# Gated delta-net and SSD mixer block, prefill plus decode samples

A Trainium2 kernel in Tile, and a series of changes to it. Each change is traced through the code, then its result is given.

Python events tagged with times are sorted and traced, and `tc.manual_schedule` keeps TensorE in that order while Tile places work on the other engines. Phase 1 runs four blocks of 512 tokens. Each block has convolutions and z products in "ip" PSUM tiles, four gated delta-net pairs (a triangular inverse completed in b2_0 to b2_4, then twelve hops through "ch" and "o"), and two SSD groups of four chunks whose first, second and third share the three "bk" slots. Mixer outputs go to `mixd` in DRAM. Phase 2 reads `mixd` back unit by unit for the output projection, while the generator `extra` interleaves the work on the 32 sample rows.

## The inputs

The reference program's inputs, by name, type and shape:

~~~text
x_prompt: float32 [1, 2048, 1024]
x_sample: float32 [8, 4, 1024]
state_ssd_conv: float32 [1, 8, 3, 1536]
state_ssm: float32 [1, 8, 16, 64, 128]
state_gdn_conv: float32 [1, 8, 3, 3072]
state_gdn: float32 [1, 8, 8, 128, 128]
c_prompt: float32 [1, 1024]
c_sample: float32 [8, 1024]
norm_w: float32 [1, 1024]
w_ada: float32 [1, 1024, 3072]
b_ada: float32 [1, 3072]
w_in: float32 [1, 1024, 6688]
ssd_conv_w: float32 [1, 4, 1536]
ssd_conv_b: float32 [1, 1536]
ssd_dt_bias: float32 [1, 16]
ssd_a_log: float32 [1, 16]
ssd_d: float32 [1, 16]
ssd_norm_w: float32 [1, 1024]
gdn_conv_w: float32 [1, 4, 3072]
gdn_dt_bias: float32 [1, 8]
gdn_a_log: float32 [1, 8]
gdn_norm_w: float32 [1, 128]
w_out: float32 [1, 2048, 1024]
final_norm_w: float32 [1024]
~~~

## The kernel

This version passes the check below. Parts that the changes do not touch are left out, as marked.

~~~python
from contextlib import ExitStack, contextmanager
import concourse.bass as bass
import concourse.tile as tile
from concourse import mybir
from concourse._compat import with_exitstack
F32 = mybir.dt.float32
F32R = mybir.dt.float32r
AF = mybir.ActivationFunctionType
ALU = mybir.AluOpType
X = mybir.AxisListType.X
P = 128
DM = 1024
SEQ = 2048
KD = 8
T = 512
NPC = SEQ // T
NC = T // P
NS = 32
SP = 3
NB = 8
PK = 4
NH = 4
EPS = 1e-6
NT = 36
def _bc(ap, shape):
    while len(ap.shape) < len(shape):
        ap = ap.unsqueeze(len(ap.shape))
    return ap.to_broadcast(shape)
# ... lines 29 to 34 left out
):
# ... lines 36 to 38 left out
    def nm(t):
        cnt[0] += 1
        return f"{t}_{cnt[0]}"
    def mk(pool, shape, tag, dt=F32):
        return pool.tile(shape, dt, tag=tag, name=nm(tag))
    const = ctx.enter_context(tc.tile_pool(name="const", bufs=1))
    dram = ctx.enter_context(tc.tile_pool(name="dram", bufs=1, space=bass.MemoryType.DRAM))
    ph1 = ctx.enter_context(ExitStack())
    pools = {}
    def psum_pools(stack, sizes, **kw):
        for tag, n in sizes.items():
            pools[tag] = stack.enter_context(
                tc.tile_pool(name=nm("ps" + tag), bufs=n, space=bass.MemoryType.PSUM, **kw))
    psum_pools(ph1, dict(ip=3, bk=3, ch=1, o=1))
    def psum(tag):
        return pools[tag].tile([P, 512], F32, tag=tag, name=nm("p" + tag))
    mixd = dram.tile([SEQ + NS, 2 * DM], F32, name="mixd")
    gated = dram.tile([9, DM], F32, name="gated")
    zsd = dram.tile([NS, 2 * DM], F32, name="zsd")
    cs = const.tile([P, 360], F32, name="cs")
# ... lines 59 to 66 left out
    vec = const.tile([P, 220], F32, name="vec")
    nc.sync.dma_start(vec[:], vecs)
    nw = vec[:, 0:8]
    bada = vec[:, 8:24]
    mixw = vec[:, 24:40]
    ct = const.tile([P, KD, 9], F32, name="ct")
    nc.sync.dma_start(ct[:], c_t)
    rw = const.tile([P, 64], F32, name="rw")
    nc.sync.dma_start(rw[:], rows.partition_broadcast(P))
    ones = const.tile([P, P], F32, name="ones")
    g.memset(ones[:], 1.0)
    mhalf = const.tile([P, 8], F32, name="mhalf")
    g.memset(mhalf[:], -0.5)
    def rsq(out, in_):
        n = in_.shape[0]
        g.tensor_tensor(out, in_, mhalf[0:n, 0:in_.shape[1]], ALU.pow)
    cw = const.tile([P, NT, 4], F32, name="cw")
    cb = const.tile([P, NT], F32, name="cb")
    v.tensor_scalar(cw[:], vec[:, 40:184].rearrange("p (t k) -> p t k", k=4), 0.5, None, ALU.mult)
    v.tensor_scalar(cb[:], vec[:, 184:220], 0.5, None, ALU.mult)
    v.tensor_scalar(mixw[:, 0:8], mixw[:, 0:8], 0.5, None, ALU.mult)
    gbias = rw[:, 0:24]
    dskip = rw[:, 48:64]
    nega = const.tile([P, 24], F32, name="nega")
    s.activation(nega[:], rw[:, 24:48], AF.Exp)
    v.tensor_scalar(nega[:], nega[:], -1.0, None, ALU.mult)
    mod = const.tile([P, KD, 9], F32, name="mod")
    s1 = const.tile([P, KD, 9], F32, name="s1")
    hw = ph1.enter_context(tc.tile_pool(name="hw", bufs=1))
    wp = ph1.enter_context(tc.tile_pool(name="wp", bufs=NH))
    xr = ph1.enter_context(tc.tile_pool(name="xr", bufs=3))
    keep = ph1.enter_context(tc.tile_pool(name="keep", bufs=1))
    b1 = ph1.enter_context(tc.tile_pool(name="b1", bufs=1))
    b2 = ph1.enter_context(tc.tile_pool(name="b2", bufs=2))
    pt2 = ph1.enter_context(tc.tile_pool(name="pt2", bufs=2))
    b4 = ph1.enter_context(tc.tile_pool(name="b4", bufs=4))
    trp = ph1.enter_context(tc.tile_pool(name="trp", bufs=4))
    cvp = ph1.enter_context(tc.tile_pool(name="cvp", bufs=6))
    events = []
    def at(tau, f):
        events.append((tau, len(events), f))
    marks = {}
    now = [0.0]
    def mark(e, ins):
        marks.setdefault(e, []).append((now[0], ins))
        return ins
# ... lines 113 to 120 left out
    th9 = keep.tile([P, KD, 9], F32, name="th9")
    sc = keep.tile([P, KD, 9], F32, name="sc")
# ... lines 123 to 125 left out
    ADA = ("kT", "vs", "qd", "kd", "A", "U")
# ... lines 127 to 142 left out
    def ada_shift(hb):
        ada_cols(hb, mod[:, hb * 4:hb * 4 + 4, :])
    def ada_scale(hb):
        ks = slice(hb * 4, hb * 4 + 4)
        ada_cols(2 + hb, s1[:, ks, :])
        v.scalar_tensor_tensor(s1[:, ks, :], s1[:, ks, :], 1.0, _bc(nw[:, ks], [P, 4, 9]), ALU.add, ALU.mult)
# ... lines 149 to 164 left out
    hhi = hw.tile([P, KD, T + NS], F32R, name="hhi")
    hlo = hw.tile([P, KD, T + NS], F32R, name="hlo")
    wg2 = keep.tile([P, KD, 64], F32R, name="wg2")
    id2 = keep.tile([64, 32], F32, name="id2")
    for q in (0, 32):
        v.tensor_copy(id2[q:q + 32], ident[q:q + 32, q:q + 32])
    halo = keep.tile([P, NT, 3], F32, name="halo")
    g.memset(halo[:], 0.0)
    sraw = dram.tile([P, NT, NS], F32, name="sraw")
    sg = keep.tile([P, 8, P], F32, name="sg")
    g.memset(sg[:], 0.0)
    hs = keep.tile([P, 2, 512], F32, name="hs")
    g.memset(hs[:], 0.0)
    dtx = keep.tile([P, 8, 64], F32, name="dtx")
    dt2 = keep.tile([P, 8, 64], F32, name="dt2")
    p1x = keep.tile([P, 8, 64], F32, name="p1x")
    p2x = keep.tile([P, 8, 64], F32, name="p2x")
    for t in (dtx, dt2, p1x, p2x):
        g.memset(t[:], 0.0)
    lid = keep.tile([P, 8, 32], F32, name="lid")
# ... lines 185 to 193 left out
    def split(hi, lo, src):
        s.copy(hi, src)
        v.tensor_tensor(lo, src, hi, ALU.subtract)
# ... lines 197 to 203 left out
    def load_wg():
        wg = mk(xr, [P, T], "xin")[:, 0:KD * 32].rearrange("p (k c) -> p k c", k=KD)
        nc.sync.dma_start(wg, w_gate)
        split(wg2[:, :, 0:32], wg2[:, :, 32:64], wg)
    def row_stats(src, n, ss, pool, tag):
        sh = mk(b2, [P, 2], "ssq2")
        xs = []
        for i in range(2):
            xt = mk(pool, [P, T], tag)
            nc.sync.dma_start(xt[0:n], src[:, i * 512:(i + 1) * 512])
            jk = mk(b1, [P, 512], "xsq", mybir.dt.bfloat16)
            s.activation(jk[0:n], xt[0:n], AF.Square, accum_out=sh[0:n, i:i + 1])
            xs.append(xt)
        v.tensor_tensor(ss, sh[0:n, 0:1], sh[0:n, 1:2], ALU.add)
        return xs
    stats = {}
    def stat_tile(p, tt, pool, tag):
        if tt == 0:
            stats[p] = mk(b1, [P, NC], "xss")
        t0 = p * T + tt * P
        row_stats(x_p[t0:t0 + P], P, stats[p][:, tt:tt + 1], pool, tag)
    def stat_row(p):
        r = rstd(stats[p][:], P, 1.0 / DM)
        dg = mk(b2, [P, NC, P], "E")
        for c in range(NC):
            v.tensor_scalar(dg[:, c, :], ident, r[:, c:c + 1], None, ALU.mult)
        pr = psum("bk")
        pe.matmul(pr[:], ones[:], dg[:].rearrange("p c t -> p (c t)"), start=True, stop=True)
        rb = mk(b1, [P, T], "sq")
        s.copy(rb[:], pr[:])
        stats[p] = rb
    xks = {}
    def stat_first():
        pr = psum("bk")
        for k in range(KD):
            xks[k] = xk = (mk(cvp, [P, T], "cv") if k < 6 else mk(b1, [P, T], ("xD", "xdt")[k - 6]))[:]
            nc.sync.dma_start(xk, x_pT[:, k, 0:T])
            sq_ = mk(b2 if k % 2 else b4, [P, NC, P], "LE"[k % 2])[:].rearrange("p c t -> p (c t)")
            s.activation(sq_, xk, AF.Square)
            for c in range(NC):
                pe.matmul(pr[:, c:c + 1], sq_[:, c * P:(c + 1) * P], ones[:, 0:1], start=(k == 0 and c == 0),
                          stop=(k == KD - 1), skip_group_check=True)
        stats[0] = mk(b1, [P, NC], "xss")
        v.tensor_copy(stats[0][:], pr[:, 0:NC])
    def h_load(p, k):
# ... lines 249 to 274 left out
    def gate_set(n, m, raw, tril, allones):
        def t(tag, w=24):
            return mk(b1, [P, w, m], f"g{m}_" + tag)[0:n]
# ... lines 278 to 330 left out
        rd = dram.tile([w24, n], F32, name=nm("rowsd"))
# ... lines 332 to 369 left out
    def gates_s():
        raw = state["raw"]
        for d in gate_set(NS, 1, raw[0:NS, NC:NC + 1, :], tri_s, blk_s):
            if d:
                state["s"] = d
            else:
                yield
        yield
        d = state["s"]
        agb = mk(b1, [P, 24, NB], "gs_agb")[0:NS]
        v.tensor_tensor(agb, _bc(d["ag"][:, :, 0], [NS, 24, NB]), bm_s.unsqueeze(1).to_broadcast([NS, 24, NB]),
                        ALU.mult)
        pc = psum("bk")
        pe.matmul(pc[:, 0:24 * NB], ones[0:NS, :], agb.rearrange("p h b -> p (h b)"), start=True, stop=True)
        et = const.tile([P, 24, NB], F32, name="gs_et")
        s.activation(et[:].rearrange("p h b -> p (h b)"), pc[:, 0:24 * NB], AF.Exp)
        d["et"] = et
        yield
# ... lines 388 to 417 left out
    def halo_terms(t0, n):
        hc = mk(b2, [P, 6, 3], "hc")
        tm = mk(b2, [P, 6, 2], "hct")
        h, w = halo[:, t0:t0 + n, :], cw[:, t0:t0 + n, :]
        g.tensor_tensor(hc[:, 0:n, :], h, _bc(w[:, :, 0], [P, n, 3]), ALU.mult)
        g.tensor_tensor(tm[:, 0:n, :], h[:, :, 1:3], _bc(w[:, :, 1], [P, n, 2]), ALU.mult)
        g.tensor_tensor(hc[:, 0:n, 0:2], hc[:, 0:n, 0:2], tm[:, 0:n, :], ALU.add)
        g.tensor_tensor(tm[:, 0:n, 0:1], h[:, :, 2:3], _bc(w[:, :, 2], [P, n, 1]), ALU.mult)
        g.tensor_tensor(hc[:, 0:n, 0:1], hc[:, 0:n, 0:1], tm[:, 0:n, 0:1], ALU.add)
        return hc
    fills = []
    def fill(tau, parts):
        d = {}
        fills.append((tau, parts, d))
        return d
    def conv_tile(tau, n, p, ci, hc, dst):
        d = fill(tau, [(n, 0, False), (n, 1, False)])
        def mm(pp, hf, cols, i):
            hi, lo = wt[d["i0"] + hf]
            for k in range(4):
                kk = hf * 4 + k
                for a, b in ((hi, hhi), (hi, hlo), (lo, hhi)):
                    pe.matmul(pp, a[:, k, :], b[:, kk, cols], start=(i == 0), stop=(i == 23))
                    i += 1
        def conv(pp, c0, w, u, tail, hcv):
            s.activation(u[:, c0:c0 + w], pp[:, 0:w], AF.Identity, bias=cb[:, ci:ci + 1], scale=cw[:, ci, 3:4])
            for k in range(3):
                dd = 3 - k
                v.scalar_tensor_tensor(u[:, c0 + dd:c0 + w], pp[:, 0:w - dd], cw[:, ci, k:k + 1],
                                       u[:, c0 + dd:c0 + w], ALU.mult, ALU.add)
                if tail is not None:
                    v.scalar_tensor_tensor(u[:, c0:c0 + dd], tail[:, 3 - dd:3], cw[:, ci, k:k + 1],
                                           u[:, c0:c0 + dd], ALU.mult, ALU.add)
            if c0 == 0:
                v.tensor_tensor(u[:, 0:3], u[:, 0:3], hcv, ALU.add)
            if c0 + w == T:
                s.copy(halo[:, ci, :], pp[:, w - 3:w])
            s.activation(pp[:, 0:w], u[:, c0:c0 + w], AF.Tanh)
            mark("DVE", v.scalar_tensor_tensor(u[:, c0:c0 + w], pp[:, 0:w], 1.0, u[:, c0:c0 + w], ALU.add, ALU.mult))
        def q0():
            want(d["i0"])
            d["pp"] = pp = psum("ip")
            if p != SP:
                mm(pp[:], 0, slice(0, T), 0)
                return
            nb = (T + NS) // 2
            mm(pp[:, 0:nb], 0, slice(0, nb), 0)
            mm(pp[:, 0:nb], 1, slice(0, nb), 12)
            d["u"] = u = dst()
            d["tail"] = tail = mk(b2, [P, 3], "tail")
            s.copy(tail[:], pp[:, nb - 3:nb])
            conv(pp, 0, nb, u, None, hc())
        def q1():
            if p != SP:
                want(d["i0"] + 1)
                mm(d["pp"][:], 1, slice(0, T), 12)
                conv(d["pp"], 0, T, dst(), None, hc())
                return
            nb = (T + NS) // 2
            w = T - nb
            pp = psum("ip")
            mm(pp[:, 0:nb], 0, slice(nb, 2 * nb), 0)
            mm(pp[:, 0:nb], 1, slice(nb, 2 * nb), 12)
            sr = mk(b2, [P, NS], "sr")
            s.copy(sr[:], pp[:, w:nb])
            nc.sync.dma_start(sraw[:, ci, :], sr[:])
            conv(pp, nb, w, d["u"], d["tail"], None)
        at(tau, q0)
        at(tau + 1, q1)
    def z_pair(tau, n, p, mcol, done):
        d = fill(tau, [(n, j, True) for j in range(4)])
        def quantum(j):
            want(d["i0"] + j)
            ws = [w[:].rearrange("p (t k) c -> p t k c", t=2) for w in wt[d["i0"] + j]]
            for bk in range(2):
                if j == 0:
                    d[bk] = psum("ip")
                for k in range(2 * j, 2 * j + 2):
                    for i in range(2):
                        c = bk * 2 + i
                        cols = slice(c * P, (c + 1) * P)
                        zmm(d[bk][:, i * 256:(i + 1) * 256], k, cols, ws, i == 0)
            if p == SP:
                if j == 0:
                    d["s"] = psum("bk")
                for k in range(2 * j, 2 * j + 2):
                    zmm(d["s"][0:NS, 0:256], k, slice(T, T + NS), ws, True)
            if j == 3:
                zt = mk(b4, [P, NC, 256], "z")
                for bk in range(2):
                    zf = zt[:, bk * 2:bk * 2 + 2, :].rearrange("p a b -> p (a b)")
                    s.activation(zf, d[bk][:], AF.Tanh, scale=0.5)
                    v.scalar_tensor_tensor(zf, zf, 1.0, d[bk][:], ALU.add, ALU.mult)
                if p == SP:
                    zs_ = mk(trp, [P, T], "tr")[0:NS, 0:256]
                    s.activation(zs_, d["s"][0:NS, 0:256], AF.Tanh, scale=0.5)
                    v.scalar_tensor_tensor(zs_, zs_, 1.0, d["s"][0:NS, 0:256], ALU.add, ALU.mult)
                    nc.sync.dma_start(zsd[:, mcol:mcol + 256], zs_)
                done(zt)
        def zmm(out, k, cols, ws, first):
            for e, (a, b) in enumerate(((hhi, 0), (hhi, 1), (hlo, 0))):
                pe.matmul(out.rearrange("p (t c) -> p t c", t=2), a[:, k, cols], ws[b][:, :, k % 2, :],
                          start=(first and k == 0 and e == 0), stop=(k == KD - 1 and e == 2), skip_group_check=True)
        for j in range(4):
            at(tau + j, lambda j=j: quantum(j))
    def gdn_pair(p, pr, so, zq, e, dch):
        st = dict()
        h0 = 2 * pr
        G = lambda: state[p]
        def pair_tile(tag):
            st[tag] = mk(pt2, [P, 8, P], tag)
            return st[tag]
        def kdst(b):
            if b == 0:
                pair_tile("kT")
            return st["kT"][:, b * 4:b * 4 + 4, :].rearrange("p c t -> p (c t)")
        def tdst(name, b):
            st[name, b] = mk(trp, [P, T], "tr")
            return st[name, b][:]
        def kT(b, c):
            return st["kT"][:, b * 4 + c, :]
        tiles_ = []
        for b, j in ((0, 1), (0, 0), (1, 1), (1, 0), (0, 2), (1, 2)):
            dst = (lambda b=b: kdst(b)) if j == 1 else (lambda b=b, j=j: tdst("qkv"[j], b))
            tiles_.append((zw["g", h0 + b] + j, 3 * (h0 + b) + j, lambda b=b, j=j: st["hc"][:, 3 * b + j, :], dst))
        def get_hc():
            st["hc"] = halo_terms(6 * pr, 6)
        at(so - 1, get_hc)
# ... lines 546 to 644 left out
        def ud_store():
            st["ud"] = ud = dram.tile([4, 8, 32, 32], F32, name=nm("ud"))
            for b in range(4):
                nc.sync.dma_start(ud[b].rearrange("c j i -> j c i"), st["U"][32 * b:32 * b + 32, :, 32 * b:32 * b + 32])
# ... lines 649 to 672 left out
        def dd_store():
            st["dd"] = dd = dram.tile([4, 8, 32, 32], F32, name=nm("dd"))
            for q in range(4):
                nc.sync.dma_start(dd[:].rearrange("b c (r g) i -> g (b c) r i", g=4)[q], st["dl"][32 * q:32 * q + 32])
        def dd_load():
            U = st["U"]
            with hold("SP"):
                for b in range(4):
                    nc.sync.dma_start(U[32 * b:32 * b + 32, :, 32 * b:32 * b + 32],
                                      st["dd"][b].rearrange("c j i -> j c i"))
        at(so + (15.1 if pr == 0 else 14.4), ud_store)
        at(so + 16.3, ul_load)
        for m in range(31):
            at(so + 20.5 + m * 0.23, lambda m=m: lane(m))
        at(so + 27.7, dd_store)
        at(so + 29.4, dd_load)
        def b2_0():
            U = st["U"]
            with hold("DVE", lag=2.6):
                v.transpose(dtx[0:32, :, 0:32], U[0:32, :, 0:32])
                v.transpose(dtx[64:96, :, 32:64], U[64:96, :, 64:96])
                v.transpose(dt2[0:32, :, 0:32], U[0:32, :, 0:32])
                v.transpose(dt2[32:64, :, 32:64], U[32:64, :, 32:64])
        def b2_1():
            U = st["U"]
            pw = psum("bk")
            pwv = pw[:, 0:256].rearrange("p (c n) -> p c n", c=8)
            for c in range(8):
                for i in range(2):
                    o = 64 * i + 32
                    pe.matmul(pw[o:o + 32, c * 32:(c + 1) * 32], U[:, c, o:o + 32], dtx[:, c, i * 32:(i + 1) * 32],
                              start=True, stop=True)
            v.tensor_copy(p1x[32:64, :, 0:32], pwv[32:64])
            s.copy(p1x[96:128, :, 32:64], pwv[96:128])
        def b2_2():
            U = st["U"]
            pz = psum("bk")
            pzv = pz[:, 0:256].rearrange("p (c n) -> p c n", c=8)
            for c in range(8):
                cc = slice(c * 32, (c + 1) * 32)
                pe.matmul(pz[0:32, cc], p1x[:, c, 0:32], U[:, c, 32:64], start=True, stop=True)
                pe.matmul(pz[32:64, cc], U[:, c, 32:64], p1x[:, c, 0:32], start=True, stop=True)
                pe.matmul(pz[64:96, cc], p1x[:, c, 32:64], U[:, c, 96:128], start=True, stop=True)
            v.tensor_copy(dt2[32:64, :, 0:32], pzv[32:64])
            v.tensor_copy(U[0:32, :, 32:64], pzv[0:32])
            s.copy(U[64:96, :, 96:128], pzv[64:96])
        def b2_3():
            U = st["U"]
            pw = psum("bk")
            for c in range(8):
                pe.matmul(pw[64:128, c * 64:(c + 1) * 64], U[:, c, 64:128], dt2[:, c, :], start=True, stop=True)
            s.copy(p2x[64:128], pw[64:128, :].rearrange("p (c n) -> p c n", c=8))
        def b2_4():
            U = st["U"]
            pz = psum("bk")
            for c in range(8):
                pe.matmul(pz[0:64, c * 64:(c + 1) * 64], p2x[:, c, :], U[:, c, 64:128], start=True, stop=True)
            v.tensor_copy(U[0:64, :, 64:128], pz[0:64, :].rearrange("p (c n) -> p c n", c=8))
        at(so + 32.4 + e, b2_0)
        for i, f in enumerate((b2_1, b2_2, b2_3, b2_4)):
            at(so + 33 + e + 1.3 * i, f)
        def hop(c, i):
            sl = [slice(b * P, (b + 1) * P) for b in range(2)]
            S = [sg[:, h0 + b, :] for b in range(2)]
            if i == 0:
                p1 = psum("ch")
                for b in range(2):
                    pe.matmul(p1[:, sl[b]], kT(b, c), S[b], start=True, stop=True)
                st["po"] = po = psum("o")
                for b in range(2):
                    pe.matmul(po[:, sl[b]], st["qd"][:, b * 4 + c, :], S[b], start=(b == 0), stop=False,
                              skip_group_check=True)
                st["xx"] = xx = mk(b1, [P, 2, P], "xx")
                for b in range(2):
                    v.scalar_tensor_tensor(xx[:, b], p1[:, sl[b]], G()["nec"][:, h0 + b, c:c + 1],
                                           st["vs"][:, b * 4 + c, :], ALU.mult, ALU.add)
            elif i == 1:
                p2 = psum("ch")
                for b in range(2):
                    pe.matmul(p2[:, sl[b]], st["U"][:, b * 4 + c, :], st["xx"][:, b], start=True, stop=True)
                st["vp"] = vp = mk(b1, [P, 2, P], "vp")
                for b in range(2):
                    s.mul(vp[:, b], p2[:, sl[b]], st["cj"][:, b * 4 + c:b * 4 + c + 1])
            else:
                p3, po, vp = psum("ch"), st["po"], st["vp"]
                for b in range(2):
                    pe.matmul(p3[:, sl[b]], st["kd"][:, b * 4 + c, :], vp[:, b], start=True, stop=True)
                for b in range(2):
                    pe.matmul(po[:, sl[b]], st["A"][:, b * 4 + c, :], vp[:, b], start=False, stop=True,
                              skip_group_check=True)
                for b in range(2):
                    v.scalar_tensor_tensor(S[b], S[b], G()["et"][:, 16 + h0 + b, c:c + 1], p3[:, sl[b]], ALU.mult,
                                           ALU.add)
                s.copy(st["qd"][:].rearrange("p (b c) t -> p b c t", b=2)[:, :, c, :],
                       po[:, 0:256].rearrange("p (b t) -> p b t", b=2))
        def fin():
            qd, z = st["qd"], st["z"]
            ss = mk(b2, [P, 8], "oss")
            jk = mk(b1, [P, P], "njk", mybir.dt.bfloat16)
            for i in range(8):
                s.activation(jk[:], qd[:, i, :], AF.Square, accum_out=ss[:, i:i + 1])
            co = out_coef(st["s"][:], ss[:], P, 8, b2)
            for b in range(2):
                for i in range(4 * b, 4 * b + 4):
                    s.mul(qd[:, i, :], qd[:, i, :], co[:, i:i + 1])
                zb = z[:, :, b * P:(b + 1) * P]
                v.tensor_tensor(zb, qd[:, 4 * b:4 * b + 4, :], zb, ALU.mult)
            nc.sync.dma_start(mixd[p * T:(p + 1) * T, DM + pr * 256:DM + (pr + 1) * 256].rearrange(
                "(c t) d -> t c d", t=P), z[:])
        for c in range(NC):
            for i in range(3):
                at(so + 38.2 + e + (3 * c + i) * dch, lambda c=c, i=i: hop(c, i))
        at(so + 37.9 + e + 12 * dch, fin)
    def out_coef(st_s, ss, n, m, pool):
        a = mk(pool, [P, m], "oa")[0:n]
        g.tensor_tensor(a, st_s, st_s, ALU.mult)
        g.tensor_tensor(a, a, ss, ALU.mult)
        g.tensor_scalar(a, a, 1.0 / P, EPS, ALU.mult, ALU.add)
        b = mk(pool, [P, m], "ob")[0:n]
        rsq(b, a)
        g.tensor_tensor(b, b, st_s, ALU.mult)
        g.tensor_scalar(b, b, 0.5, None, ALU.mult)
        return b
    def ssd_out(n, py, poff, xD, ec, z0, z1, rows_, gi, p1, p2):
        t = mk(p1, [P, 512], "st")[0:n]
        v.tensor_tensor(t.rearrange("p (h d) -> p h d", h=8), poff.rearrange("p (h d) -> p h d", h=8),
                        _bc(ec, [n, 8, 64]), ALU.mult)
        v.tensor_tensor(t, t, py, ALU.add)
        g.tensor_tensor(t, t, xD, ALU.add)
        ssd_fin(n, t, z0, z1, rows_, gi, p1, p2)
    def ssd_fin(n, y, z0, z1, rows_, gi, p1, p2):
        v.tensor_tensor(y[:, 0:256], y[:, 0:256], z0, ALU.mult)
        v.tensor_tensor(y[:, 256:512], y[:, 256:512], z1, ALU.mult)
        ss = mk(p2, [P, 1], "yss")[0:n]
        jk = mk(p1, [P, 512], "xsq", mybir.dt.bfloat16)[0:n]
        s.activation(jk, y, AF.Square, accum_out=ss)
        m = mk(p2, [P, 1], "ym")[0:n]
        v.tensor_scalar(m, ss, 0.25 / 512, EPS, ALU.mult, ALU.add)
        r = mk(p2, [P, 1], "yr")[0:n]
        rsq(r, m)
        s.mul(y, y, r)
        nc.sync.dma_start(mixd[rows_, gi * 512:(gi + 1) * 512], y)
    def ssd_group(p, gi, tx, tf, tch, dch):
        st = {}
        G = lambda: state[p]
        wn = zw["s", gi]
        h8 = slice(gi * 8, gi * 8 + 8)
        H = hs[:, gi, :]
        def get_hc():
            st["hc"] = halo_terms(24 + 6 * gi, 6)
        at(tx - 1.5, get_hc)
        def dst(i):
            st["cv", i] = mk(cvp, [P, T], "cv")
            return st["cv", i][:]
        for i, n in enumerate((wn + 2, wn + 5, wn + 6, wn + 7, wn + 8, wn + 9)):
            conv_tile(tx + 2 * i if i < 4 else tf + 6 * (i - 4), n, p, 24 + 6 * gi + i,
                      lambda i=i: st["hc"][:, i, :], lambda i=i: dst(i))
        for i in range(2):
            z_pair(tf + 2 + 6 * i, wn + 3 * i, p, gi * 512 + i * 256, lambda zt, i=i: st.update({("z", i): zt}))
        def chunk(c):
            cs_ = slice(c * P, (c + 1) * P)
            d = {}
            def load():
                rv = G()["rd"][:].rearrange("(h c) t -> h c t", c=NC)
                d["gms"] = []
                for q in range(2):
                    L = mk(b4, [P, 4, P], "L")
                    with hold("SP"):
                        nc.sync.dma_start(L[:], rv[gi * 8 + q * 4:gi * 8 + q * 4 + 4, c, :].partition_broadcast(P))
                    d["gms"].append(L)
            def decay():
                for q, L in enumerate(d["gms"]):
                    with hold("POOL"):
                        g.tensor_tensor(L[:], L[:], _bc(G()["gc"][:, gi * 8 + q * 4:gi * 8 + q * 4 + 4, c], [P, 4, P]),
                                        ALU.subtract)
                    g.affine_select(L[:], L[:], pattern=[[0, 4], [1, P]], compare_op=ALU.is_ge, fill=-1e30, base=0,
                                    channel_multiplier=-1)
                    s.activation(L[:], L[:], AF.Exp)
            def first():
                psc = psum("bk")
                BT, CT = st["cv", 4], st["cv", 5]
                pe.matmul(psc[:, 0:P], BT[:, cs_], CT[:, cs_], start=True, stop=True)
                pe.transpose(psc[:, P:2 * P], BT[:, cs_], ident)
                sct = mk(b2, [P, P], "sct")
                s.copy(sct[:], psc[:, P:2 * P])
                px = psum("bk")
                for i in range(4):
                    pe.transpose(px[:, i * P:(i + 1) * P], st["cv", i][:, cs_], ident)
                xD = mk(b1, [P, 512], "xD")
                xDv = xD[:].rearrange("p (h d) -> p h d", h=8)
                s.copy(xD[:], px[:])
                xdt = mk(b1, [P, 512], "xdt")
                xdv = xdt[:].rearrange("p (h d) -> p h d", h=8)
                v.tensor_tensor(xdv, px[:].rearrange("p (h d) -> p h d", h=8), _bc(G()["sp"][:, h8, c], [P, 8, 64]),
                                ALU.mult)
                g.tensor_tensor(xDv, xDv, _bc(dskip[:, h8], [P, 8, 64]), ALU.mult)
                for L in d["gms"]:
                    v.tensor_tensor(L[:], psc[:, 0:P].unsqueeze(1).to_broadcast([P, 4, P]), L[:], ALU.mult)
                d.update(sct=sct, xdt=xdt, xD=xD)
            def second():
                poff = psum("bk")
                pe.matmul(poff[:], st["cv", 5][:, cs_], H, start=True, stop=True)
                py = psum("bk")
                for i in range(8):
                    pe.matmul(py[:, i * 64:(i + 1) * 64], d["gms"][i // 4][:, i % 4, :],
                              d["xdt"][:, i * 64:(i + 1) * 64], start=True, stop=True)
                xdv = d["xdt"][:].rearrange("p (h d) -> p h d", h=8)
                g.tensor_tensor(xdv, xdv, _bc(G()["ed"][:, h8, c], [P, 8, 64]), ALU.mult)
                r0 = p * T + c * P
                ssd_out(P, py[:], poff[:], d["xD"][:], G()["ec"][:, h8, c], st["z", 0][:, c, :], st["z", 1][:, c, :],
                        slice(r0, r0 + P), gi, b1, b2)
            def third():
                pst = psum("bk")
                pe.matmul(pst[:], d["sct"][:], d["xdt"][:], start=True, stop=True)
                Hv = H.rearrange("p (h d) -> p h d", h=8)
                v.tensor_tensor(Hv, Hv, _bc(G()["et"][:, h8, c], [P, 8, 64]), ALU.mult)
                v.tensor_tensor(H, H, pst[:], ALU.add)
            t = tch + c * dch
            at(t - 6, load)
            at(t - 2.8, decay)
            at(t, first)
            at(t + 3.3, second)
            at(t + 4.7, third)
        for c in range(NC):
            chunk(c)
    QP = 106
    for p in range(NPC):
        base = QP * p
        if p:
            for k in range(KD):
                at(base - (4.6 if k < 4 else 2.4 - 0.5 * (k - 4)), lambda p=p, k=k: h_load(p, k))
                at(base - 3.1 + k // 2, lambda p=p, k=k: h_make(p, k))
        gg = gates(p)
        for i, t in enumerate((0, 1, 2.9, 7.3, 9.3) if p else (0, 2.5, 4.1, 8.3, 10.3)):
            at(base + t, lambda gg=gg: next(gg))
        if p == SP:
            gs = gates_s()
            for i in range(4):
                at(base + 20.3 + 3 * i, lambda: next(gs, None))
        lp = p == NPC - 1
        gdn_pair(p, 0, base + 2, base + 14, 2, 1.32)
        ssd_group(p, 0, base + 18, base + 42, base + 53, 4.6)
        gdn_pair(p, 1, base + 26, base + 38, 2, 1.4)
        gdn_pair(p, 2, base + 54, base + 66, 2, 1.4)
        ssd_group(p, 1, base + 70, base + 94, base + 105, 4.6)
        gdn_pair(p, 3, base + 78, base + 90, 0.3 if lp else 2, 1.3 if lp else 1.4)
        if p + 1 < NPC:
            for tt in range(NC):
                at(base + 60.4 + 4 * tt, lambda p=p, tt=tt: stat_tile(p + 1, tt, xr, "xin"))
            at(base + 90.4, lambda p=p: stat_row(p + 1))
            if p + 1 == SP:
                at(base + 94.4, h_sample)
    for _, parts, d in sorted(fills, key=lambda e: e[0]):
        d["i0"] = len(halves)
        halves.extend(parts)
    end = QP * NPC
    for j in range(2):
        part = ada_gate(j)
        for i in range(4):
            at(end + 1.5 + 8 * j + 2 * i, lambda part=part, i=i: part(2 * i))
    def second_half():
        ada_shift(1)
        ada_scale(1)
        for k in range(4, KD):
            h_load(0, k)
            h_make(0, k)
    at(2.3, second_half)
    with tc.manual_schedule(engines={mybir.EngineType.PE}):
        ada_shift(0)
        stat_first()
        stat_row(0)
        ada_scale(0)
        load_wg()
        for k in range(4):
            h_load(0, k)
            h_make(0, k)
        for now[0], _, f in sorted(events, key=lambda e: e[:2]):
            f()
    nc.sync.dma_start(conv_p, halo[:].rearrange("p t r -> p (t r)"))
# ... lines 952 to 955 left out
    def pool2(name, bufs):
        return ctx.enter_context(tc.tile_pool(name=name, bufs=bufs, reuse_waits="tile"))
    wohi, wolo = [], []
    for k in range(16):
# ... lines 960 to 963 left out
        wohi.append(wo.tile([P, DM], F32R, name=f"wohi{k}"))
        wolo.append(wo.tile([P, DM], F32R, name=f"wolo{k}"))
    w1 = pool2("w1", 1)
    gp = w1.tile([P, DM], F32, name="gp")
    nc.sync.dma_start(gp[:], gated[0, :].partition_broadcast(P))
    fw = w1.tile([P, DM], F32, name="fw")
# ... lines 970 to 999 left out
    def load_mx(t, q, w):
        t["mx"] = mk(c2, [P, DM], "mx2")
        nc.sync.dma_start(t["mx"][0:t["n"], 0:w], mixd[t["r0"]:t["r0"] + t["n"], q * 512:q * 512 + w])
# ... lines 1003 to 1034 left out
    G = state["s"]
# ... lines 1036 to 1090 left out
    def hi_lo(dst, src, los):
        s.copy(dst, src)
        for sl in los:
            v.tensor_tensor(dst[sl], src[sl], dst[sl], ALU.subtract)
    LO_W = [slice(64, P)]
    LO_M = [Q4[1], Q4[3]]
    def state_update(S, pu, et):
        g.tensor_tensor(S, S, et, ALU.mult)
        v.tensor_tensor(S, S, pu, ALU.add)
    def masked(X_, i):
        RS = mk(s1p, [P, 4, P], "RS", F32R)
# ... lines 1102 to 1110 left out
    def gdn_sample(hg, after):
# ... lines 1112 to 1127 left out
        KS = mk(s1p, [P, 4, P], "wA", F32R)
# ... lines 1129 to 1154 left out
        def fetch(n):
            jp, i = divmod(n, 2)
            if i == 0:
                st["kq"] = []
                for jj in range(2):
                    t = mk(s1p, [P, NB, 2, NS], ("kq", "wC")[jj])
                    g.tensor_tensor(t[:], cvk[:, 0:2, 2 * jp + jj, :].unsqueeze(1).to_broadcast([P, NB, 2, NS]),
                                    bmr[:].unsqueeze(2).to_broadcast([P, NB, 2, NS]), ALU.mult)
                    st["kq"].append(t)
            S0 = []
            for jj in range(2):
                t = mk(s3p, [P, 4, P], "L")
                nc.sync.dma_start(t[:], s0_gdn[h0 + 2 * jp + jj, i])
                S0.append(t)
            return S0
        st = {}
        S0 = fetch(0)
        yield
        for n in range(4):
            jp, i = divmod(n, 2)
            cols = slice(jp * P, (jp + 1) * P)
            for b in range(4):
                for jj in range(2):
                    pe.matmul(pks[64 * jj:64 * jj + 64, cols], st["kq"][jj][:, 4 * i + b].rearrange("p k t -> p (k t)"),
                              S0[jj][:, b, :], start=(i == 0 and b == 0), stop=(i == 1 and b == 3),
                              skip_group_check=True)
            if i == 1:
                for jj in range(2):
                    sl = Q4[2 * jp + jj]
                    v.scalar_tensor_tensor(xx[sl], pks[Q4[2 * jj + 1], cols], nec[sl], vs[sl], ALU.mult, ALU.add)
                    s.copy(qs[sl], pks[Q4[2 * jj], cols])
            if n < 3:
                S0 = fetch(n + 1)
            else:
                after()
            yield
        vi = xx
        for i in range(3):
            p2 = psum("bk")
            pe.matmul(p2[:, 0:P], U, vi, start=True, stop=True)
            vn = mk(s2p, [P, P], "svi")
            v.tensor_tensor(vn[:], xx, p2[:, 0:P], ALU.subtract)
            vi = vn[:]
            yield
        v.tensor_scalar(vp, vi, cj[:], None, ALU.mult)
        po = psum("o")
        pe.matmul(po[:, 0:P], A, vp, start=True, stop=True)
        v.scalar_tensor_tensor(ot, qs, stk[:, 1, gr:gr + 1], po[:, 0:P], ALU.mult, ALU.add)
        ss = mk(s2p, [P, 1], "sssq")
        s.activation(qs, ot, AF.Square, accum_out=ss[:])
        co = out_coef(sc_[:], ss[:], P, 1, s2p)
        zt = mk(s1p, [P, P], "szt")
        for j, sl in enumerate(Q4):
# ... lines 1208 to 1217 left out
        X_ = mk(s1p, [P, 4, P], "wB", F32R)
        hi_lo(X_, pv[:].rearrange("p (j d) -> p j d", j=4), LO_M)
        yield
        for j in range(4):
            for i in range(2):
                S = mk(s3p, [P, 4, P], "L")
                nc.sync.dma_start(S[:], s0_gdn[h0 + j, i])
                RS = masked(X_[:, j, :], i)
                pu = psum("bk")
                pe.matmul(pu[:], KS[:, j, :], RS[:].rearrange("p b d -> p (b d)"), start=True, stop=True)
                state_update(S[:], pu[:].rearrange("p (b d) -> p b d", b=4),
                             _bc(G["et"][:, 16 + h0 + j, i * 4:i * 4 + 4], [P, 4, P]))
                nc.sync.dma_start(gdn_s[h0 + j, i], S[:])
            yield
    def ssd_prep(gi):
        cv = mk(s1p, [P, 3, 4, NS], "cvk")[:].rearrange("p k j t -> p (k j) t")[:, 0:6]
        conv_s_tiles(24 + 6 * gi, [(cv, 0)])
        cvs["s", gi] = cv
    def ssd_sample(gi, after):
        h8 = slice(gi * 8, gi * 8 + 8)
        cv = cvs["s", gi]
        xc = mk(s1p, [P, 5, 4, NS], "cop")
# ... lines 1240 to 1245 left out
        v.tensor_tensor(xD.rearrange("p (h d) -> p h d", h=8), pxv[0:NS], _bc(dskip[0:NS, h8], [NS, 8, 64]), ALU.mult)
        xdt = mk(s1p, [P, 512], "kq")
        xdv = xdt[:].rearrange("p (h d) -> p h d", h=8)
        v.tensor_tensor(xdv, pxv, _bc(rep[:, 3, h8], [P, 8, 64]), ALU.mult)
        xB = mk(s1p, [P, 512], "wC")
# ... lines 1251 to 1255 left out
        XS = mk(s1p, [P, 512], "wA", F32R)
        hi_lo(XS, xdt, LO_M)
        Bc = xc[:, 4].rearrange("p q t -> p (q t)")
        pb = psum("bk")
        pe.transpose(pb[:, 0:P], Bc, ident)
        pe.matmul(pb[:, P:P + NS], Bc, cv[:, 5, :], start=True, stop=True)
        BX = mk(s1p, [P, P], "szt", F32R)
        hi_lo(BX, pb[:, 0:P], LO_W)
        gr4 = mk(s1p, [P, 512], "gr4")
        GM = gr4[:, 0:2 * NS].rearrange("p (a t) -> p a t", a=2)
        cz = gr4[:, 256:512].rearrange("p (b t) -> p b t", b=NB)
        v.tensor_tensor(GM, pb[:, P:P + NS].unsqueeze(1).to_broadcast([P, 2, NS]), es[:, 2 * gi:2 * gi + 2, :],
                        ALU.mult)
        g.tensor_tensor(cz, cv[:, 5:6, :].to_broadcast([P, NB, NS]), bmr[:], ALU.mult)
        after()
        poff = psum("o")
        for i in range(2):
            BS = masked(BX[:], i)
            hb = []
            for b in range(4):
                t = mk(s3p, [P, 4, P], "L")[:].rearrange("p a b -> p (a b)")
                nc.sync.dma_start(t, h0_ssm[gi, 4 * i + b])
                hb.append(t)
            yield
            for b in range(4):
                pe.matmul(poff[Q4[b], :], cz[:, b + 4 * i, :], hb[b], start=(i == 0), stop=(i == 1),
                          skip_group_check=True)
            if i == 1:
                to = mk(s1p, [P, 512], "wB")
                v.tensor_tensor(to[:].rearrange("p (h d) -> p h d", h=8), poff[:].rearrange("p (h d) -> p h d", h=8),
                                _bc(rep[:, 1, h8], [P, 8, 64]), ALU.mult)
            for b in range(4):
                if b % 2 == 0:
                    yield
                pu = psum("bk")
                pe.matmul(pu[:], BS[:, b, :], XS[:], start=True, stop=True)
                state_update(hb[b].rearrange("p (h d) -> p h d", h=8), pu[:].rearrange("p (h d) -> p h d", h=8),
                             _bc(G["et"][:, h8, 4 * i + b], [P, 8, 64]))
                nc.sync.dma_start(ssm_s[gi, 4 * i + b], hb[b])
        yield
        py = psum("bk")
        for a in range(2):
            ha = slice(a * 256, (a + 1) * 256)
            pe.matmul(py[0:NS, ha], GM[:, a, :], xB[:, ha], start=(a == 0), stop=False, skip_group_check=True)
        pe.matmul(py[0:NS, :], id4[:], to[:], start=False, stop=True, skip_group_check=True)
        zt = mk(s1p, [P, 512], "RS")[0:NS]
        nc.sync.dma_start(zt, zsd[:, gi * 512:(gi + 1) * 512])
        v.tensor_tensor(xD, py[0:NS, :], xD, ALU.add)
        ssd_fin(NS, xD, zt[:, 0:256], zt[:, 256:512], slice(SEQ, SEQ + NS), gi, s1p, s2p)
    def sample():
        work = [(gdn_prep, gdn_sample, 0), (gdn_prep, gdn_sample, 1), (ssd_prep, ssd_sample, 0),
                (ssd_prep, ssd_sample, 1)]
        work[0][0](0)
        yield
        yield
        for j, (_, f, i) in enumerate(work):
            yield from f(i, (lambda w=work[j + 1]: w[0](w[2])) if j + 1 < len(work) else (lambda: None))
            yield
    def tile_(t, out="ip"):
        return dict(n=P, r0=t * P, pos=[], out=out, gate=gp[:], xsrc=x_p[t * P:(t + 1) * P], ydst=y_p[t * P:(t + 1) * P])
    units = []
    def unit(t, q, tag, w):
        units.append(dict(n=t["n"], t=t, q=q, tag=tag, w=w, k0=q % (w // 512) * 4))
# ... lines 1319 to 1328 left out
    def load_u(j):
        if j < len(units) and units[j]["k0"] == 0:
            load_mx(units[j]["t"], units[j]["q"], units[j]["w"])
    extra = sample()
    with tc.manual_schedule(engines={mybir.EngineType.PE}):
        for k in range(4):
# ... lines 1335 to 1337 left out
        load_u(1)
        for j, u in enumerate(units):
            if j < 8 and j % 2 == 0 and u["q"] < 3:
                for k in range(4):
                    load_wo(u["q"] * 4 + 4 + k)
            mm_half(u, 0)
            if j + 1 < len(units):
                turn_q(units[j + 1])
                load_u(j + 2)
            mm_half(u, 1)
            if u["q"] == 3:
                out_end(**u["t"])
            if j >= 8:
                if u["t"] is rest[-3] and u["q"] == 2:
                    for _ in extra:
                        pass
                next(extra, None)
_OUTS = [
    ("y_p", (SEQ, DM)), ("y_s", (NS, DM)), ("conv_p", (P, NT * 3)), ("ssm_p", (P, 1024)), ("gdn_p", (P, 1024)),
# ... lines 1357 to 1438 left out
def kernel(**inputs):
# ... lines 1440 to 1447 left out
    for name, a in arr.items():
        arrays[f"in_{name}"] = a
        args.append(nc.dram_tensor(f"in_{name}", a.shape, _mybir.dt.from_np(a.dtype), kind="ExternalInput").ap())
    for name, shape in _OUTS:
        args.append(nc.dram_tensor(f"out_{name}", shape, _mybir.dt.from_np(_np.dtype("float32")),
# ... lines 1453 to 1458 left out
~~~

## The check

Each version is built for the chip and then run in the instruction-level simulator with its race detector on. The run must end, and the outputs must be finite and agree with the reference within bounds. A version can fail by a data race (a PSUM bank conflict among them), a semaphore race, a deadlock, NaN or inf, wrong values, a read of memory that it has not written, or a refusal by the build. The simulator fills memory that was never written with NaN and refuses most reads of bytes that still belong to an earlier tile. Tile gives a tile its slot at its first write; tiles of one tag take their slots in the order in which the code first writes them, while other ready work may be reordered; a deadlock over slots is found when the kernel is built.

## Change 1, to the kernel above

~~~diff
--- before.py
+++ after.py
@@ -696,26 +696,25 @@
         def b2_1():
             U = st["U"]
             pw = psum("bk")
-            pwv = pw[:, 0:256].rearrange("p (c n) -> p c n", c=8)
             for c in range(8):
-                for i in range(2):
-                    o = 64 * i + 32
-                    pe.matmul(pw[o:o + 32, c * 32:(c + 1) * 32], U[:, c, o:o + 32], dtx[:, c, i * 32:(i + 1) * 32],
-                              start=True, stop=True)
-            v.tensor_copy(p1x[32:64, :, 0:32], pwv[32:64])
-            s.copy(p1x[96:128, :, 32:64], pwv[96:128])
+                pe.matmul(pw[:, c * 64:(c + 1) * 64], U[:, c, :], dtx[:, c, :], start=True, stop=True)
+            pwv = pw[:].rearrange("p (c n) -> p c n", c=8)
+            v.tensor_copy(p1x[32:64, :, 0:32], pwv[32:64, :, 0:32])
+            s.copy(p1x[96:128, :, 32:64], pwv[96:128, :, 32:64])
         def b2_2():
             U = st["U"]
             pz = psum("bk")
-            pzv = pz[:, 0:256].rearrange("p (c n) -> p c n", c=8)
+            pzv = pz[:].rearrange("p (c n) -> p c n", c=8)
+            pb = psum("bk")
+            pbv = pb[:, 0:256].rearrange("p (c n) -> p c n", c=8)
             for c in range(8):
-                cc = slice(c * 32, (c + 1) * 32)
-                pe.matmul(pz[0:32, cc], p1x[:, c, 0:32], U[:, c, 32:64], start=True, stop=True)
-                pe.matmul(pz[32:64, cc], U[:, c, 32:64], p1x[:, c, 0:32], start=True, stop=True)
-                pe.matmul(pz[64:96, cc], p1x[:, c, 32:64], U[:, c, 96:128], start=True, stop=True)
-            v.tensor_copy(dt2[32:64, :, 0:32], pzv[32:64])
-            v.tensor_copy(U[0:32, :, 32:64], pzv[0:32])
-            s.copy(U[64:96, :, 96:128], pzv[64:96])
+                pe.matmul(pz[0:64, c * 64:c * 64 + 64].rearrange("p (a b) -> p a b", a=2), p1x[:, c, :],
+                          U[:, c, :].rearrange("p (a b) -> p a b", b=32)[:, 1:4:2, :], start=True, stop=True)
+            for c in range(8):
+                pe.matmul(pb[0:64, c * 32:c * 32 + 32], U[:, c, 0:64], p1x[:, c, 0:32], start=True, stop=True)
+            v.tensor_copy(dt2[32:64, :, 0:32], pbv[32:64])
+            v.tensor_copy(U[0:32, :, 32:64], pzv[0:32, :, 0:32])
+            s.copy(U[64:96, :, 96:128], pzv[32:64, :, 32:64])
         def b2_3():
             U = st["U"]
             pw = psum("bk")
~~~

The change replaces the 32-wide block products in b2_1 and b2_2 with wider matmuls, adds a second "bk" tile pb, and moves one result from PSUM partitions 32:64 to U[64:96]. Two things are to be checked: whether each block copied out of pw, pz and pb equals the product it held before, and whether PE order lets b2_2 obtain pz and pb together from the three "bk" slots.

Of its stationary operand, output partition m of a matmul depends only on column m. In b2_1 all 128 columns of `U[:, c, :]` meet 64 columns of dtx, so partitions 32:64, columns 0:32 and partitions 96:128, columns 32:64 hold the two former products. In b2_2 `[:, 1:4:2, :]` selects U columns 32:64 and 96:128, so `pzv[0:32, :, 0:32]`, `pzv[32:64, :, 32:64]` and `pbv[32:64]` equal the three former blocks. A quadrant move already stands in `s.copy(qs[sl], pks[Q4[2 * jj], cols])`.

pz and pb take two of three "bk" slots. In block SP, pair 1's z work (zq = base + 38) holds `d["s"]` while pair 0's b2_2 runs at 38.3, and pair 3's does so while pair 2's b2_2 runs at 90.3: one plus two is three.

Pair 1's b2_2 at 62.3 meets chunk 2's first at 62.2. Its psc drains, because third of chunk 0 freed an sct buffer; only px waits, for xdt, until third of chunk 1. One plus two fit again, and the copies that empty pz and pb need nothing from third, so pst gets a slot.

Verdict: it passes the check.

Result: the version passed the check.

## Change 2, to the kernel above

~~~diff
--- before.py
+++ after.py
@@ -227,11 +227,13 @@
         dg = mk(b2, [P, NC, P], "E")
         for c in range(NC):
             v.tensor_scalar(dg[:, c, :], ident, r[:, c:c + 1], None, ALU.mult)
+        yield
         pr = psum("bk")
         pe.matmul(pr[:], ones[:], dg[:].rearrange("p c t -> p (c t)"), start=True, stop=True)
         rb = mk(b1, [P, T], "sq")
         s.copy(rb[:], pr[:])
         stats[p] = rb
+        yield
     xks = {}
     def stat_first():
         pr = psum("bk")
@@ -772,11 +774,10 @@
             for i in range(8):
                 s.activation(jk[:], qd[:, i, :], AF.Square, accum_out=ss[:, i:i + 1])
             co = out_coef(st["s"][:], ss[:], P, 8, b2)
-            for b in range(2):
-                for i in range(4 * b, 4 * b + 4):
-                    s.mul(qd[:, i, :], qd[:, i, :], co[:, i:i + 1])
-                zb = z[:, :, b * P:(b + 1) * P]
-                v.tensor_tensor(zb, qd[:, 4 * b:4 * b + 4, :], zb, ALU.mult)
+            for i in range(8):
+                b, c = divmod(i, 4)
+                zs_ = z[:, c, b * P:(b + 1) * P]
+                v.scalar_tensor_tensor(zs_, qd[:, i, :], co[:, i:i + 1], zs_, ALU.mult, ALU.mult)
             nc.sync.dma_start(mixd[p * T:(p + 1) * T, DM + pr * 256:DM + (pr + 1) * 256].rearrange(
                 "(c t) d -> t c d", t=P), z[:])
         for c in range(NC):
@@ -892,7 +893,7 @@
             at(t - 2.8, decay)
             at(t, first)
             at(t + 3.3, second)
-            at(t + 4.7, third)
+            at(t + 5.1, third)
         for c in range(NC):
             chunk(c)
     QP = 106
@@ -910,16 +911,18 @@
             for i in range(4):
                 at(base + 20.3 + 3 * i, lambda: next(gs, None))
         lp = p == NPC - 1
-        gdn_pair(p, 0, base + 2, base + 14, 2, 1.32)
+        gdn_pair(p, 0, base + 2, base + 14, 1.5, 1.32)
         ssd_group(p, 0, base + 18, base + 42, base + 53, 4.6)
-        gdn_pair(p, 1, base + 26, base + 38, 2, 1.4)
-        gdn_pair(p, 2, base + 54, base + 66, 2, 1.4)
+        gdn_pair(p, 1, base + 26, base + 38, 1.5, 1.4)
+        gdn_pair(p, 2, base + 54, base + 66, 1.5, 1.4)
         ssd_group(p, 1, base + 70, base + 94, base + 105, 4.6)
-        gdn_pair(p, 3, base + 78, base + 90, 0.3 if lp else 2, 1.3 if lp else 1.4)
+        gdn_pair(p, 3, base + 78, base + 90, 0 if lp else 1.5, 1.3 if lp else 1.4)
         if p + 1 < NPC:
             for tt in range(NC):
                 at(base + 60.4 + 4 * tt, lambda p=p, tt=tt: stat_tile(p + 1, tt, xr, "xin"))
-            at(base + 90.4, lambda p=p: stat_row(p + 1))
+            sr = stat_row(p + 1)
+            for i in range(2):
+                at(base + 88.4 + 2.4 * i, lambda sr=sr: next(sr))
             if p + 1 == SP:
                 at(base + 94.4, h_sample)
     for _, parts, d in sorted(fills, key=lambda e: e[0]):
@@ -940,7 +943,8 @@
     with tc.manual_schedule(engines={mybir.EngineType.PE}):
         ada_shift(0)
         stat_first()
-        stat_row(0)
+        for _ in stat_row(0):
+            pass
         ada_scale(0)
         load_wg()
         for k in range(4):
~~~

The change splits stat_row into two timed steps, fuses the scaling in fin into scalar_tensor_tensor, moves third to t + 5.1, and shortens the gdn_pair offsets. Two things are to be checked: whether dg can hold its "E" slot across the yield without blocking work earlier in PE order, and whether third can obtain pst while the next chunk's first waits for the single xdt slot.

VectorE writes dg from `ident` and `r`, and dg's one PE reader is the matmul after the first yield. The steps run at base + 88.4 and 90.8. b2 has two "E" buffers. The printed PE events between, b2_1 at 88.5, b2_2 at 89.8 and pair 3's z work at 90, use "bk" and "ip". The matmul needs only `ones`, dg and a "bk" tile taken in the same step, so dg's hold ends when PE reaches it.

Chunk c+1's first stands at t + 4.6, chunk c's third at t + 5.1. px keeps one slot until third has read xdt. psc drains: third of chunk c-1 freed an sct buffer at t + 0.5. In block SP `d["s"]` from base + 66 and px make two, so pst takes the third. second of chunk c+1, at t + 7.9, still follows the update of H.

In fin, `divmod(i, 4)` pairs `qd[:, i, :]` with `z[:, c, b * P:(b + 1) * P]`, the former product. With offset 0, b2_0 at so + 32.4 still follows dd_load at so + 29.4.

Verdict: it passes the check.

Result: the version passed the check.

## Change 3, to the kernel above

~~~diff
--- before.py
+++ after.py
@@ -84,7 +84,6 @@
     cb = const.tile([P, NT], F32, name="cb")
     v.tensor_scalar(cw[:], vec[:, 40:184].rearrange("p (t k) -> p t k", k=4), 0.5, None, ALU.mult)
     v.tensor_scalar(cb[:], vec[:, 184:220], 0.5, None, ALU.mult)
-    v.tensor_scalar(mixw[:, 0:8], mixw[:, 0:8], 0.5, None, ALU.mult)
     gbias = rw[:, 0:24]
     dskip = rw[:, 48:64]
     nega = const.tile([P, 24], F32, name="nega")
~~~

The change deletes the line that multiplies mixw[:, 0:8] by 0.5 during setup. Two things are to be checked: whether the values that z_pair and ssd_fin leave in the first DM columns of mixd have the scale that an unhalved mixw[:, 0:8] requires, and whether the factor 0.25 / 512 in ssd_fin gives an r that yields that scale.

z_pair forms `(tanh(z / 2) + 1) * z`, by `scale=0.5` and the following scalar_tensor_tensor. Since sigmoid(z) is (tanh(z / 2) + 1) / 2, this is 2·silu(z). The same form goes to `zsd` for the sample rows. The SSD value y itself is at true scale, because cw and cb are halved before the convolution's own tanh. ssd_fin multiplies y by z0 and z1, so it holds twice the gated value.

In ssd_fin, ss is therefore four times the true sum of squares, and `0.25 / 512` brings m back to the true mean plus EPS. r is the true reciprocal root, yet `s.mul(y, y, r)` applies it to the doubled y. The first DM columns of `mixd` thus hold twice the normalized value. The eight columns of `mixw[:, 0:8]` cover those 8 × 128 features and carried the missing 0.5.

The delta-net half differs: out_coef multiplies by 0.5 itself. Without the deleted line the SSD contribution is doubled in y_p and y_s. The convolution and state outputs do not pass through this weight and stay right.

Verdict: it gives wrong values.

Result: the version gave wrong values.

~~~text
output 0 (1, 2048, 1024): relative error 1.833e-01 (under 2e-2 is asked for); farthest at (0, 9, 747): 4.27456521987915 for 2.056774616241455
output 1 (8, 4, 1024): relative error 1.943e-01 (under 2e-2 is asked for); farthest at (2, 2, 179): -4.166234970092773 for -2.3811192512512207
output 2 (1, 1, 3, 1536): relative error 4.985e-07 (under 2e-2 is asked for); farthest at (0, 0, 0, 145): 2.7167165279388428 for 2.7167134284973145
output 3 (1, 1, 16, 64, 128): relative error 7.578e-06 (under 2e-2 is asked for); farthest at (0, 0, 7, 41, 126): 0.4279499053955078 for 0.42794033885002136
output 4 (1, 1, 3, 3072): relative error 5.056e-07 (under 2e-2 is asked for); farthest at (0, 0, 0, 1147): 2.040966033935547 for 2.0409631729125977
[cut]
~~~

## Change 4, to the kernel above

~~~diff
--- before.py
+++ after.py
@@ -853,7 +853,7 @@
                 BT, CT = st["cv", 4], st["cv", 5]
                 pe.matmul(psc[:, 0:P], BT[:, cs_], CT[:, cs_], start=True, stop=True)
                 pe.transpose(psc[:, P:2 * P], BT[:, cs_], ident)
-                sct = mk(b2, [P, P], "sct")
+                sct = mk(b1, [P, P], "sct")
                 s.copy(sct[:], psc[:, P:2 * P])
                 px = psum("bk")
                 for i in range(4):
~~~

The change allocates sct in first from the one-buffer pool b1 instead of the two-buffer pool b2. Two things are to be checked: whether the next chunk's copy into sct can wait for third's matmul on the previous sct without a cycle in PE order, and whether the three "bk" slots still give third its pst while psc and px await their readers.

With dch 4.6, first of chunk c+1 is at t + 4.6 and third of chunk c at t + 4.7, so PE runs that first before that third. third's matmul reads chunk c's sct. b1 has one buffer, so `s.copy(sct[:], psc[:, P:2 * P])` of chunk c+1 waits for third of chunk c, and psc stays held. px stays held too: its xdt product waits for the same matmul to release the single xdt slot. Two "bk" slots now depend on third, which needs one more for pst.

In block SP, z_pair takes `d["s"] = psum("bk")` at j == 0 and reads it out at j == 3. Pair 2 has zq = base + 66, so its quanta run at 66, 67, 68 and 69. Group 0's chunk 3 first is at 53 + 13.8 = 66.8, and chunk 2's third at 66.9.

The three slots are then `d["s"]`, psc and px. pst waits for one. `d["s"]` waits for quanta behind third in PE order; psc waits for sct and px for xdt, both behind third. The circle is closed.

Verdict: it deadlocks.

Result: the version deadlocked.

~~~text
DeadlockException: Deadlock detected!
Tile whi_3405_19450 (needed by I-19452, InstTensorCopy from kernel.py::415) is waiting for a slot of tag 'whi' of pool 'wp' (bufs=4); all of that tag's slots are held by whi_3353_19173, whi_3376_19307, whi_3379_19313, whi_3398_19401.
Tile xin_3443_19704 (needed by I-19705, InstDMACopy from kernel.py::412) is waiting for a slot of tag 'xin' of pool 'xr' (bufs=3); all of that tag's slots are held by xin_3404_19448, xin_3413_19521, xin_3419_19572.
Tile sct_3392_19381 (needed by I-19382, InstTensorCopy from kernel.py::857) is waiting for a slot of tag 'sct' of pool 'b1' (bufs=1); all of that tag's slots are held by sct_3331_19037.
[cut]
~~~

## Change 5, on top of change 1

~~~diff
--- before.py
+++ after.py
@@ -227,11 +227,13 @@
         dg = mk(b2, [P, NC, P], "E")
         for c in range(NC):
             v.tensor_scalar(dg[:, c, :], ident, r[:, c:c + 1], None, ALU.mult)
+        yield
         pr = psum("bk")
         pe.matmul(pr[:], ones[:], dg[:].rearrange("p c t -> p (c t)"), start=True, stop=True)
         rb = mk(b1, [P, T], "sq")
         s.copy(rb[:], pr[:])
         stats[p] = rb
+        yield
     xks = {}
     def stat_first():
         pr = psum("bk")
@@ -719,7 +721,7 @@
             U = st["U"]
             pw = psum("bk")
             for c in range(8):
-                pe.matmul(pw[64:128, c * 64:(c + 1) * 64], U[:, c, 64:128], dt2[:, c, :], start=True, stop=True)
+                pe.matmul(pw[:, c * 64:(c + 1) * 64], U[:, c, :], dt2[:, c, :], start=True, stop=True)
             s.copy(p2x[64:128], pw[64:128, :].rearrange("p (c n) -> p c n", c=8))
         def b2_4():
             U = st["U"]
@@ -727,9 +729,9 @@
             for c in range(8):
                 pe.matmul(pz[0:64, c * 64:(c + 1) * 64], p2x[:, c, :], U[:, c, 64:128], start=True, stop=True)
             v.tensor_copy(U[0:64, :, 64:128], pz[0:64, :].rearrange("p (c n) -> p c n", c=8))
-        at(so + 32.4 + e, b2_0)
+        at(so + 31.7 + e, b2_0)
         for i, f in enumerate((b2_1, b2_2, b2_3, b2_4)):
-            at(so + 33 + e + 1.3 * i, f)
+            at(so + 33 + e + 1.45 * i, f)
         def hop(c, i):
             sl = [slice(b * P, (b + 1) * P) for b in range(2)]
             S = [sg[:, h0 + b, :] for b in range(2)]
@@ -764,12 +766,14 @@
                                            ALU.add)
                 s.copy(st["qd"][:].rearrange("p (b c) t -> p b c t", b=2)[:, :, c, :],
                        po[:, 0:256].rearrange("p (b t) -> p b t", b=2))
+                if c == 0:
+                    st["oss"] = mk(b2, [P, 8], "oss")
+                for b in range(2):
+                    n = b * 4 + c
+                    jk = mk(b1, [P, P], "njk", mybir.dt.bfloat16)
+                    s.activation(jk[:], st["qd"][:, n, :], AF.Square, accum_out=st["oss"][:, n:n + 1])
         def fin():
-            qd, z = st["qd"], st["z"]
-            ss = mk(b2, [P, 8], "oss")
-            jk = mk(b1, [P, P], "njk", mybir.dt.bfloat16)
-            for i in range(8):
-                s.activation(jk[:], qd[:, i, :], AF.Square, accum_out=ss[:, i:i + 1])
+            qd, z, ss = st["qd"], st["z"], st["oss"]
             co = out_coef(st["s"][:], ss[:], P, 8, b2)
             for b in range(2):
                 for i in range(4 * b, 4 * b + 4):
@@ -780,8 +784,8 @@
                 "(c t) d -> t c d", t=P), z[:])
         for c in range(NC):
             for i in range(3):
-                at(so + 38.2 + e + (3 * c + i) * dch, lambda c=c, i=i: hop(c, i))
-        at(so + 37.9 + e + 12 * dch, fin)
+                at(so + 38.7 + e + (3 * c + i) * dch, lambda c=c, i=i: hop(c, i))
+        at(so + 38.4 + e + 12 * dch, fin)
     def out_coef(st_s, ss, n, m, pool):
         a = mk(pool, [P, m], "oa")[0:n]
         g.tensor_tensor(a, st_s, st_s, ALU.mult)
@@ -891,7 +895,7 @@
             at(t - 2.8, decay)
             at(t, first)
             at(t + 3.3, second)
-            at(t + 4.7, third)
+            at(t + 5.1, third)
         for c in range(NC):
             chunk(c)
     QP = 106
@@ -909,16 +913,18 @@
             for i in range(4):
                 at(base + 20.3 + 3 * i, lambda: next(gs, None))
         lp = p == NPC - 1
-        gdn_pair(p, 0, base + 2, base + 14, 2, 1.32)
+        gdn_pair(p, 0, base + 2, base + 14, 1.5, 1.32)
         ssd_group(p, 0, base + 18, base + 42, base + 53, 4.6)
-        gdn_pair(p, 1, base + 26, base + 38, 2, 1.4)
-        gdn_pair(p, 2, base + 54, base + 66, 2, 1.4)
+        gdn_pair(p, 1, base + 26, base + 38, 1.5, 1.4)
+        gdn_pair(p, 2, base + 54, base + 66, 1.5, 1.4)
         ssd_group(p, 1, base + 70, base + 94, base + 105, 4.6)
-        gdn_pair(p, 3, base + 78, base + 90, 0.3 if lp else 2, 1.3 if lp else 1.4)
+        gdn_pair(p, 3, base + 78, base + 90, 0.5 if lp else 1.5, 1.3 if lp else 1.4)
         if p + 1 < NPC:
             for tt in range(NC):
                 at(base + 60.4 + 4 * tt, lambda p=p, tt=tt: stat_tile(p + 1, tt, xr, "xin"))
-            at(base + 90.4, lambda p=p: stat_row(p + 1))
+            sr = stat_row(p + 1)
+            for i in range(2):
+                at(base + (93.6, 96.4)[i], lambda sr=sr: next(sr))
             if p + 1 == SP:
                 at(base + 94.4, h_sample)
     for _, parts, d in sorted(fills, key=lambda e: e[0]):
@@ -939,7 +945,8 @@
     with tc.manual_schedule(engines={mybir.EngineType.PE}):
         ada_shift(0)
         stat_first()
-        stat_row(0)
+        for _ in stat_row(0):
+            pass
         ada_scale(0)
         load_wg()
         for k in range(4):
~~~

The change splits stat_row into two timed steps, widens the b2_3 matmul, moves the Square sums from fin into hop, and shifts several event times. Two things are to be checked: whether dg can keep its "E" slot between the two steps without stopping PE, and whether third at t + 5.1 can run while the next chunk's first waits for xdt.

dg is written at base + 93.6 and read by the matmul at 96.4. It takes one of b2's two "E" buffers and leaves the other. Among the printed PE events between are conv_tile at 94 and 95, pair 2's hops at 94.2 and 95.6, and a z quantum at 96; they use "ip", "ch" and "o". The matmul's "bk" tile is taken in its own step, and `rb` is in place before the next block's h_load at base + 101.4.

first of chunk c+1 is at t + 4.6, third of chunk c at t + 5.1. px holds one slot until xdt is released. psc drains into the sct buffer that third of chunk c-1 freed at t + 0.5. In block SP `d["s"]` plus px make two at 66.8, leaving one for pst; b2_3 at 114.4 also falls inside such a gap, and its copy to p2x frees its tile.

b2_3's rows 64:128 keep their product. Each hop with i == 2 squares `qd[:, b * 4 + c]` after copying it, so four values of c fill all eight "oss" columns before fin.

Verdict: it passes the check.

Result: the version passed the check.
